# A change to a kernel

A Trainium2 kernel in raw Bass. Each change is traced through the code before it is run; then its result is given, and at the end why.

## The inputs

From the reference program:

~~~python
D_MODEL = 1024
BATCH = 1
SEQ = 1024
DEPTH = 1
DEC_BATCH = 8
DEC_SEQ = 16
PAST_LEN = 1024
CHUNK = 64
Q_BLOCK = 128
HGRN_DK = 128
HGRN_DV = 128
HGRN_HEADS = D_MODEL // HGRN_DK
DIFF_DH = 64
DIFF_HEADS = D_MODEL // (2 * DIFF_DH)
DIFF_SCALE = DIFF_DH ** -0.5
MEM_LEN = 256
MEM_HEADS = 4
MEM_DH = D_MODEL // MEM_HEADS
REL_BUCKETS = 32
REL_MAX_DIST = 128
D_FF = 256 * ((8 * D_MODEL // 3 + 255) // 256)
FFN_CONV = 3
N_BRANCH = 3
BRANCH_W = D_MODEL
RMS_EPS = 1e-6
IN_WIDTHS = (HGRN_HEADS * HGRN_DK, HGRN_HEADS * HGRN_DK, HGRN_HEADS * HGRN_DV, HGRN_HEADS * HGRN_DV,
             DIFF_HEADS * 2 * DIFF_DH, DIFF_HEADS * 2 * DIFF_DH, DIFF_HEADS * 2 * DIFF_DH,
             MEM_HEADS * MEM_DH, N_BRANCH * D_MODEL)
IN_COLS = sum(IN_WIDTHS)
kernel_name = "hybrid_stream_hgrn2_diffattn_step"
_drawn_inputs = setup_inputs
def setup_inputs(seed: int = 0) -> dict:
    key = jax.random.key(seed)
    ks = jax.random.split(key, 32)
    def nrm(k, shape, scale):
        return scale * jax.random.normal(k, shape, jnp.float32)
    return {
        "x_prompt": nrm(ks[0], (BATCH, SEQ, D_MODEL), 1.0),
        "x_sample": nrm(ks[1], (DEC_BATCH, DEC_SEQ, D_MODEL), 1.0),
        "mem_prompt": nrm(ks[2], (BATCH, MEM_LEN, D_MODEL), 1.0),
        "cache_diff_k": nrm(ks[3], (DEPTH, DEC_BATCH, DIFF_HEADS, PAST_LEN, 2 * DIFF_DH), 1.0),
        "cache_diff_v": nrm(ks[4], (DEPTH, DEC_BATCH, DIFF_HEADS, PAST_LEN, 2 * DIFF_DH), 1.0),
        "cache_mem_k": nrm(ks[5], (DEPTH, DEC_BATCH, MEM_HEADS, MEM_LEN, MEM_DH), 1.0),
        "cache_mem_v": nrm(ks[6], (DEPTH, DEC_BATCH, MEM_HEADS, MEM_LEN, MEM_DH), 1.0),
        "state_hgrn": nrm(ks[7], (DEPTH, DEC_BATCH, HGRN_HEADS, HGRN_DK, HGRN_DV), 0.5),
        "state_ffn_conv": nrm(ks[8], (DEPTH, DEC_BATCH, FFN_CONV - 1, 2 * D_FF), 1.0),
        "rel_bias": nrm(ks[9], (REL_BUCKETS, DIFF_HEADS), 0.5),
        "hgrn_lb_logits": nrm(ks[10], (DEPTH + 1, HGRN_HEADS * HGRN_DK), 1.0),
        "norm_attn": 1.0 + nrm(ks[11], (DEPTH, D_MODEL), 0.05),
        "w_in": nrm(ks[12], (DEPTH, D_MODEL, IN_COLS), D_MODEL ** -0.5),
        "hgrn_onorm": 1.0 + nrm(ks[13], (DEPTH, HGRN_DV), 0.05),
        "diff_lambda": nrm(ks[14], (DEPTH, 4, DIFF_DH), 0.1),
        "diff_subln": 1.0 + nrm(ks[15], (DEPTH, 2 * DIFF_DH), 0.05),
        "mem_norm": 1.0 + nrm(ks[16], (DEPTH, D_MODEL), 0.05),
        "w_mem_kv": nrm(ks[17], (DEPTH, D_MODEL, 2 * MEM_HEADS * MEM_DH), D_MODEL ** -0.5),
        "w_branch": nrm(ks[18], (DEPTH, N_BRANCH, BRANCH_W, D_MODEL), BRANCH_W ** -0.5),
        "w_out": nrm(ks[19], (DEPTH, D_MODEL, D_MODEL), D_MODEL ** -0.5),
        "norm_ffn": 1.0 + nrm(ks[20], (DEPTH, D_MODEL), 0.05),
        "w_up": nrm(ks[21], (DEPTH, D_MODEL, 2 * D_FF), D_MODEL ** -0.5),
        "conv_w": nrm(ks[22], (DEPTH, FFN_CONV, 2 * D_FF), FFN_CONV ** -0.5),
        "conv_b": nrm(ks[23], (DEPTH, 2 * D_FF), 0.02),
        "w_down": nrm(ks[24], (DEPTH, D_FF, D_MODEL), D_FF ** -0.5),
        "norm_final": 1.0 + nrm(ks[25], (D_MODEL,), 0.05),
    }
def setup_inputs(seed=0):
    import zlib
    import numpy as np
    out = dict(_drawn_inputs(seed))
    spreads = {}
    factors = {'hgrn_onorm': 3.449, 'conv_b': 4.292, 'diff_subln': 3.769, 'cache_mem_k': 2.784}
    for name, (base, spread) in spreads.items():
        noise = np.random.default_rng([zlib.crc32(name.encode()), seed]).standard_normal(out[name].shape)
        drawn = base * np.exp(spread * noise) if base else spread * noise
        out[name] = jnp.asarray(drawn.astype(out[name].dtype))
    for name, factor in factors.items():
        out[name] = (out[name] * factor).astype(out[name].dtype)
    return out
~~~

## The kernel

This version passes the check below. Parts that the changes do not touch are left out, as marked.

~~~python
import math
from contextlib import ExitStack
import concourse.bass as bass
from concourse import mybir
F32 = mybir.dt.float32
F32R = mybir.dt.float32r
U32 = mybir.dt.uint32
ALU = mybir.AluOpType
ACT = mybir.ActivationFunctionType
AX = mybir.AxisListType
ds = bass.ds
P = 128
D = 1024
# ... lines 14 to 17 left out
PT = SEQ // P
# ... lines 19 to 33 left out
class Count:
    def __init__(self, eng, sem):
        self.eng, self.sem, self.base, self.k, self.i, self.per = eng, sem, 0, 0, 0, 0
# ... lines 37 to 41 left out
    def done(self, ins):
        self.k += 1
        ins.then_inc(self.sem, 1)
        self.eng.wait_ge(self.sem, self.i * self.per + (self.base + self.k))
class Program:
# ... lines 47 to 53 left out
    def sem(self, name):
        return self.ctx.enter_context(self.nc.semaphore(name))
    def setup(self):
# ... lines 57 to 64 left out
        self.w_dma = [self.sem("weight_landed0"), self.sem("weight_landed1")]
        self.w_hi, self.w_lo = self.sem("weight_hi_ready"), self.sem("weight_lo_ready")
        self.full = self.sem("result_full")
        self.free = [self.sem("group0_free"), self.sem("group1_free")]
        self.cv, self.ca, self.cp = (self.sem(f"{n}_chain") for n in ("dve", "act", "pool"))
# ... lines 70 to 122 left out
    def transposes(self, pe, out, src, nt=NT):
        for t in range(nt):
            last = pe.transpose(out[:, t // TPC, (t % TPC) * P:(t % TPC + 1) * P], src[:, t * P:(t + 1) * P],
# ... lines 126 to 132 left out
def norm_phase(g):
# ... lines 134 to 143 left out
    landed = [g.sem("x_landed0"), g.sem("x_landed1")]
    consts_in, summed, root, rstd, scaled, h_hi, h_lo, lb_sub, lb_exp = (
        g.sem(n) for n in ("norm_consts_in", "x_summed", "x_root", "x_rstd_ready", "x_scaled", "h_hi", "h_lo",
                           "lb_shifted", "lb_exp"))
    base_s = g.sem("base_constants")
    def x_rows(t):
        return g.x["x_prompt"][0, t * P:(t + 1) * P, :] if t < PT else g.x["x_sample"].rearrange("b s d -> (b s) d")
    with nc.Block() as block:
        @block.sync
        def _(sp):
            sp.dma_start(g.ident[:], g.c["ident"]).then_inc(consts_in, 16)
            with nc.allow_non_contiguous_dma(reason="columns of 1024 values"):
                sp.dma_start(gcol[:], columns(g.x["norm_attn"][0])).then_inc(consts_in, 16)
                for n in range(2):
                    sp.dma_start(lbl[:, n, :], columns(g.x["hgrn_lb_logits"][n])).then_inc(consts_in, 16)
# ... lines 159 to 183 left out
        def _(dve):
            dve.memset(g.ones[:], 1.0 / P).then_inc(base_s, 1)
            dve.memset(g.eps[:], EPS).then_inc(base_s, 1)
            dve.sem_inc(g.free[0], 1)
            dve.sem_inc(g.free[1], 1)
            dve.wait_ge(consts_in, 64)
# ... lines 190 to 196 left out
            g.dve.done(dve.tensor_tensor(g.lb[:], lbl[:, 0, :], lbm[:], ALU.mult))
            g.dve.done(dve.tensor_tensor(g.lb1[:], lbl[:, 1, :], lbm[:], ALU.mult))
            g.dve.done(dve.tensor_scalar(g.lb1n[:], g.lb1[:], -1.0, None, ALU.mult))
            for t in range(NT):
# ... lines 201 to 203 left out
                dve.tensor_scalar(xr[:, t % 2, :], xr[:, t % 2, :], rs[:], None, ALU.mult).then_inc(scaled, 1)
# ... lines 205 to 208 left out
                g.freed(dve.tensor_tensor(tmp[:], ps[:, 0:2, :].rearrange("p c (k n) -> p (c k) n", n=P),
                                          gcol[:].unsqueeze(2).to_broadcast([P, KT, P]), ALU.mult), t)
# ... lines 211 to 219 left out
        def _(pe):
            pe.wait_ge(consts_in, 64)
# ... lines 222 to 230 left out
def hgrn_phase(g):
# ... lines 232 to 247 left out
    consts_in, s0_in, out_st, out_ns, out_y = (
        g.sem(n) for n in ("hgrn_consts_in", "sample_states_in", "states_out", "sample_states_out", "y0_out"))
    sc_turn = g.sem("scores_turn")
    out_gt = [g.sem("hgrn_gate0_out"), g.sem("hgrn_gate1_out")]
    (sig, key_r, fg_r, logf_r, b_r, q_r, d_r, e_r, xr_r, xl_r, gs_r, v_r, gt_r, qexp_r, qe_r, dk_r, kexp_r, kd_r, kdr_r,
     vm_r, el_r, st_r, ns_r, sq_r, o_r, rt_r, y1_r, y_r, s0_used, zero_r) = (g.sem(n) for n in (
# ... lines 254 to 269 left out
    with nc.Block() as block:
        @block.sync
        def _(sp):
            sp.dma_start(keep[:], g.c["scan_keep"]).then_inc(consts_in, 16)
            sp.dma_start(masks[:], g.c["level_masks"]).then_inc(consts_in, 16)
            sp.dma_start(srow[:], g.c["stream_rows"]).then_inc(consts_in, 16)
            with nc.allow_non_contiguous_dma(reason="one column"):
                sp.dma_start(onorm[:], columns(g.x["hgrn_onorm"][0])).then_inc(consts_in, 16)
# ... lines 278 to 291 left out
        def _(act):
            act.wait_ge(zero_r, 1)
# ... lines 294 to 355 left out
        def _(dve):
            dve.memset(sc[:], 0.0).then_inc(zero_r, 1)
            dve.memset(st[:, 0, :], 0.0).then_inc(st_r, 1)
            dve.sem_inc(s0_used, 1)
            for stored in (out_y, out_st, out_ns, *out_gt):
                dve.sem_inc(stored, 16)
            dve.wait_ge(consts_in, 64)
            with dve.Fori(0, HEADS) as i:
# ... lines 364 to 367 left out
                dve.tensor_scalar(kk[:], fg[:], lb1n, lb1, ALU.mult, ALU.add).then_inc(key_r, 1)
                dve.wait_ge(key_r, i + 1)
                dve.tensor_scalar(fg[:], fg[:], lb1, lb, ALU.mult, ALU.add).then_inc(fg_r, 1)
                dve.wait_ge(logf_r, i + 1)
                dve.tensor_tensor_scan(bb[:], keep[:], fg[:], 0.0, ALU.mult, ALU.add).then_inc(b_r, 1)
# ... lines 373 to 381 left out
                def right(l):
# ... lines 383 to 386 left out
                    dve.tensor_tensor(x, d, q, ALU.mult).then_inc(xr_r, 1)
                def scores(k, m, nt, before):
# ... lines 389 to 391 left out
                    dve.sem_inc(sc_turn, 1)
# ... lines 393 to 430 left out
                for t in range(PT):
                    dve.wait_ge(st_r, i * PT + (t + 1))
                    dve.scalar_tensor_tensor(st[:, t + 1, :], st[:, t, :], el[:, t:t + 1],
                                             ps[:, t // 4, (t % 4) * P:(t % 4 + 1) * P], ALU.mult, ALU.add)\
                        .then_inc(st_r, 1)
                dve.wait_ge(s0_in, i * 16 + 16)
                dve.tensor_tensor(ns[:], s0[:], el[:, PT:].unsqueeze(2).to_broadcast([P, DEC_B, P]), ALU.mult)\
# ... lines 438 to 442 left out
                dve.scalar_tensor_tensor(d0[:], d0[:], onorm[:], d1[:], ALU.mult, ALU.mult).then_inc(y1_r, 1)
                dve.wait_ge(y1_r, i + 1)
                dve.tensor_tensor(d0[:], d0[:], gs[:], ALU.mult).then_inc(y_r, 1)
        @block.gpsimd
        def _(pool):
            pool.wait_ge(consts_in, 64)
            with pool.Fori(0, HEADS) as i:
                def left(l):
# ... lines 451 to 454 left out
                    pool.tensor_tensor(x, d, k, ALU.mult).then_inc(xl_r, 1)
# ... lines 456 to 459 left out
                pool.tensor_tensor(qe[:], qe[:], qq[:], ALU.mult).then_inc(qe_r, 1)
# ... lines 461 to 467 left out
                pool.tensor_tensor(vm[:], vv[:, SEQ:].unsqueeze(1).to_broadcast([P, DEC_B, P]),
                                   srow[:].unsqueeze(2).to_broadcast([P, DEC_B, P]), ALU.mult).then_inc(vm_r, 1)
# ... lines 470 to 474 left out
                pool.tensor_tensor(kd[:], kd[:], kk[:], ALU.mult).then_inc(kd_r, 1)
        @block.tensor
        def _(pe):
            with pe.Fori(0, HEADS) as i:
# ... lines 479 to 511 left out
                ps = take(R_ST)
                pe.wait_ge(g.free[(g.r + R_KD) % 2], i * (NR // 2) + ((g.r + R_KD) // 2 + 2))
                for t in range(PT):
                    rows = slice(t * P, (t + 1) * P)
                    pe.matmul(ps[:, t // 4, (t % 4) * P:(t % 4 + 1) * P], kdr[:, rows], vv[:, rows],
                              start=True, stop=True)
                pe.wait_ge(vm_r, i + 1)
                for n in range(2):
                    last = pe.matmul(ps[:, 2 + n, :], kdr[:, SEQ:], vm[:, 4 * n:4 * n + 4, :].rearrange("p b n -> p (b n)"),
                                     start=True, stop=True)
                last.then_inc(g.full, 1)
                ps = take(R_O)
                pe.wait_ge(g.free[(g.r + R_L[6]) % 2], i * (NR // 2) + ((g.r + R_L[6]) // 2 + 2))
                pe.wait_ge(qe_r, i + 1)
                pe.wait_ge(st_r, i * PT + PT)
                pe.wait_ge(s0_in, i * 16 + 16)
                for t in range(NT):
                    rows = slice(t * P, (t + 1) * P)
                    o = ps[:, t // TPC, (t % TPC) * P:(t % TPC + 1) * P]
                    last = pe.matmul(o, vv[:, rows], sc[:, rows], start=True, stop=(t == 0))
                    if 0 < t < PT:
                        last = pe.matmul(o, st[:, t, :], qe[:, rows], start=False, stop=True)
                for b in range(DEC_B):
                    last = pe.matmul(o[:, b * DEC_S:(b + 1) * DEC_S], s0[:, b, :],
                                     qe[:, SEQ + b * DEC_S:SEQ + (b + 1) * DEC_S], start=False, stop=(b == DEC_B - 1))
                last.then_inc(g.full, 1)
                ps = take(R_MS)
                pe.wait_ge(sq_r, i + 1)
                for c in range(NC):
                    last = pe.matmul(ps[:, c, 0:CW], g.ones[:], sq[:, c * CW:(c + 1) * CW], start=True, stop=True)
                last.then_inc(g.full, 1)
                pe.wait_ge(g.full, i * NR + (g.r + R_MS + 1))
                pe.wait_ge(ns_r, i + 1)
                pe.sem_inc(s0_used, 1)
    g.r += HEADS * NR
    g.w += HEADS * NW
    ctx.close()
class Results:
    def __init__(self, g, names):
        self.g, self.k, self.n, self.base = g, {n: k for k, n in enumerate(names)}, len(names), g.r
        assert len(self.k) == len(names)
    def full_value(self, n, i):
        return i * self.n + (self.base + self.k[n] + 1)
    def take(self, pe, n, i=0):
        r = self.base + self.k[n]
        pe.wait_ge(self.g.free[r % 2], i * (self.n // 2) + (r // 2 + 1))
        return self.g.psum[r % 2]
    def ready(self, eng, n, i=0):
        eng.wait_ge(self.g.full, self.full_value(n, i))
        return self.g.psum[(self.base + self.k[n]) % 2]
    def freed(self, ins, n):
        ins.then_inc(self.g.free[(self.base + self.k[n]) % 2], 1)
    def wait_freed(self, eng, n, i=0):
        r = self.base + self.k[n]
        eng.wait_ge(self.g.free[r % 2], i * (self.n // 2) + (r // 2 + 2))
def flat(ap):
    return ap.rearrange("p a n -> p (a n)")
def diff_phase(g):
    nc = g.nc
    ctx = ExitStack()
    qq, kk, vr, ot, sq, gt, qn, kn, vt = (g.sb(n, [P, ROWS], ctx=ctx) for n in (
        "diff_q", "diff_k", "diff_v_rows", "diff_out", "diff_squares", "diff_gate", "next_q", "next_k", "next_v"))
    kr = vt
    pb = g.sb("probs", [P, 4, ROWS], ctx=ctx)
    wb = g.sb("weights", [P, 2, ROWS], ctx=ctx)
    wt = g.sb("weights_t", [P, 2, ROWS], ctx=ctx)
    kc = g.sb("cached_k", [P, 2, PAST // P, P], ctx=ctx)
    vc = g.sb("cached_v", [P, 4, PAST // P, P], ctx=ctx)
    hbp = g.sb("head_bias_prompt", [P, 2 * P], ctx=ctx)
    hbs = g.sb("head_bias_sample", [P, 2, 2 * P], ctx=ctx)
    qb = g.sb("query_blocks", [P, DEC_B, 2 * DEC_S], ctx=ctx)
    orow = g.sb("sample_out_rows", [P, 2, P], ctx=ctx)
    msum = g.sb("map_sum", [P, P // 2], ctx=ctx)
    nm, sm, cf = (g.sb(n, [P, 2, 2], ctx=ctx) for n in ("row_max", "row_sum", "row_factor"))
    nlam, sgn, subl = (g.sb(n, [P, 1], ctx=ctx) for n in ("minus_lambda", "row_sign", "subln_col"))
    chid, shid = wb[:, 0, 0:2 * P], wb[:, 1, 0:2 * P].rearrange("p (g n) -> p g n", g=2)
    toep = wt[:, 0, 0:HEADS * DEC_S].rearrange("p (h n) -> p h n", h=HEADS)
    dl = wt[:, 1, 0:4 * DH].rearrange("p (a b n) -> p a b n", a=2, b=2)
    lsum, mrow = nm[:, 0, :], nm[:, 1, :]
    table, hot, brow = kk[0:BUCKETS, 0:HEADS], qq[0:BUCKETS, 0:NREL], vr[0:HEADS, 0:NREL]
    bp = vc[:, 0:2].rearrange("p a t n -> p (a t n)").rearrange("p (h n) -> p h n", h=HEADS)
    bn = vc[:, 2]
    bs = kc[:].rearrange("p a t n -> p (a t n)").rearrange("p (h g n) -> p h g n", h=HEADS, g=2)
    consts_in, brow_out, bias_in, near_r, tables_out, lam_r, lexp_r, zero_r = (g.sem(n) for n in (
        "diff_consts_in", "bias_row_out", "bias_in", "bias_tables_ready", "bias_tables_out", "lambda_products",
        "lambda_exp", "diff_zeroed"))
    kc_in, vc_in = [g.sem(f"cached_k{n}_in") for n in range(2)], [g.sem(f"cached_v{n}_in") for n in range(4)]
    hbp_in, hbs_in = g.sem("head_bias_prompt_in"), g.sem("head_bias_sample_in")
    out_k, out_v, out_y, out_gt = (g.sem(n) for n in ("diff_k_out", "diff_v_out", "y1_out", "diff_gate_out"))
    (over_r, nm_r, w_r, sq_r, ln_r, rs_r, y_r, gt_r) = (g.sem(n) for n in (
        "next_head_copied", "row_max_ready", "weights_ready", "diff_squares_ready", "diff_log_ready",
        "diff_rstd_ready", "y1_ready", "diff_gate_ready"))
    NQ = PT
    NW = 4
    first = 3
    before = Results(g, ["BR", "Q", "K", "V"])
    g.r += before.n
    R = Results(g, ["S0", "VT", "S1", "KR", "S2", "T0", "S3", "T1", "S4", "T2", "S5", "T3", "S6", "T4", "S7", "T5",
                    "T6", "T7", "KT0", "T8", "KT1", "KT2", "KT3", "SL0", "KT4", "KT5", "KT6", "KT7", "PT0", "SL1",
                    "OS0", "PT1", "G", "OS1", "OC", "MS"])
    assert R.n % 2 == 0
    riders = dict(zip(("VT", "KR", "T0", "T1", "T2", "T3", "T4", "T5", "T6", "KT4", "G", "MS"),
                      [(p, c) for p in range(4) for c in range(NC)]))
    Q_LAST, K_LAST, V_LAST = "T0", "T3", "T6"
    def rides(n, last):
        return n in riders and not (last and riders[n][0] < 3)
    def bank(n):
        return 3 if n in ("VT", "KR", "MS") else 2
    def keys(t):
        return (t + 1) * P
    kd = g.x["cache_diff_k"][0]
    vd = g.x["cache_diff_v"][0]
    tabs = g.s["head_bias"]
    with nc.Block() as block:
        @block.sync
        def _(sp):
            sp.dma_start(table, g.x["rel_bias"]).then_inc(consts_in, 16)
            sp.dma_start(hot, g.c["bucket_hot"]).then_inc(consts_in, 16)
            sp.dma_start(chid, g.c["chunk_hidden"]).then_inc(consts_in, 16)
            sp.dma_start(shid, g.c["stream_hidden"]).then_inc(consts_in, 16)
            sp.dma_start(mrow, g.c["map_rows"]).then_inc(consts_in, 16)
            sp.dma_start(msum[:], g.c["map_sum"]).then_inc(consts_in, 16)
            sp.dma_start(wt[:, 1, 0:4 * DH], g.x["diff_lambda"].rearrange("a b n -> a (b n)").to_broadcast([P, 4 * DH]))\
                .then_inc(consts_in, 16)
            with nc.allow_non_contiguous_dma(reason="one column"):
                sp.dma_start(subl[:], columns(g.x["diff_subln"][0])).then_inc(consts_in, 16)
            g.load_w(sp, g.w_in(W_DV), 2)
            before.wait_freed(sp, "BR")
            row = g.s["bias_row"]
            sp.dma_start(row, brow.unsqueeze(1).to_broadcast([HEADS, P, NREL])).then_inc(brow_out, 16)
            sp.wait_ge(brow_out, 16)
            shifted = row.rearrange("h p n -> h (p n)")[:, 127:127 + P * (NREL - 1)]\
                .rearrange("h (p n) -> p h n", n=NREL - 1)
            sp.dma_start(bp, shifted[:, :, 0:2 * P]).then_inc(bias_in, 16)
            for m in range(P // DEC_S):
                rows = slice(m * DEC_S, (m + 1) * DEC_S)
                sp.dma_start(bn[rows, :, :], shifted[0:DEC_S, :, 0:P]).then_inc(bias_in, 16)
                sp.dma_start(toep[rows, :, :], shifted[0:DEC_S, :, P:P + DEC_S]).then_inc(bias_in, 16)
            g.load_w(sp, g.w_in(W_DQ + 1), 3)
            g.load_w(sp, g.w_in(W_DK + 1), 4)
            sp.wait_ge(near_r, 1)
            sp.dma_start(tabs[:, :, 0:2 * P].rearrange("h p n -> p h n"), bp).then_inc(tables_out, 16)
            for n in range(2):
                at = 2 * P * (n + 1)
                sp.dma_start(tabs[:, :, at:at + P].rearrange("h p n -> p h n"), bn).then_inc(tables_out, 16)
                sp.dma_start(tabs[:, :, at + P:at + 2 * P].rearrange("h p n -> p h n"), bs[:, :, n, :])\
                    .then_inc(tables_out, 16)
            sp.wait_ge(tables_out, 80)
            def load_bias(buf, a, h, landed):
                sp.dma_start(buf, tabs[ds(h, 1), :, a:a + 2 * P * (1 if a == 0 else 2)]
                             .rearrange("h p n -> p (h n)")).then_inc(landed, 16)
            load_bias(hbp[:], 0, 0, hbp_in)
            load_bias(hbs[:].rearrange("p g n -> p (g n)"), 2 * P, 0, hbs_in)
            def cached(src, i, b):
                return src[b, ds(i, 1)].rearrange("h (t p) d -> p (h t) d", p=P)
            def load_k(i, b):
                if b >= 2:
                    sp.wait_ge(g.full, R.full_value(f"KT{b - 2}", i))
                sp.dma_start(kc[:, b % 2], cached(kd, i, b)).then_inc(kc_in[b % 2], 16)
            def load_v(i, b):
                sp.dma_start(vc[:, b % 4], cached(vd, i, b)).then_inc(vc_in[b % 4], 16)
            def head(i, following, last=False):
                sp.wait_ge(g.full, i * R.n + R.base)
                load_k(i, 0)
                load_k(i, 1)
                for b in range(4):
                    load_v(i, b)
                g.load_w(sp, following[0], first + 2, i, NW)
                if not last:
                    g.load_w(sp, following[1], first + 3, i, NW)
                for src, name, n, stored in ((vr, "dv", "VT", out_v), (kr, "dk", "KR", out_k)):
                    R.wait_freed(sp, n, i)
                    sp.dma_start(g.o[f"{name}_prompt"][0, 0, ds(i, 1)].rearrange("h (t p) d -> p (h t) d", p=P),
                                 src[:, 0:SEQ].rearrange("p (t d) -> p t d", d=P)).then_inc(stored, 16)
                    sp.dma_start(g.o[f"{name}_sample"][0, :, ds(i, 1)].rearrange("b h s d -> b (h s) d"),
                                 src[:, SEQ:]).then_inc(stored, 16)
# ... lines 688 to 715 left out
        def _(act):
            act.wait_ge(lam_r, 1)
            act.activation(lsum, lsum, ACT.Exp).then_inc(lexp_r, 1)
# ... lines 719 to 724 left out
            act.wait_ge(brow_out, 16)
# ... lines 726 to 815 left out
        def _(dve):
            dve.memset(qb[:], 0.0).then_inc(zero_r, 1)
            dve.sem_inc(out_y, 16)
            dve.sem_inc(out_gt, 16)
            dve.sem_inc(out_v, 32)
            dve.sem_inc(out_k, 32)
            dve.sem_inc(y_r, 1)
            dve.wait_ge(consts_in, 128)
            g.dve.done(dve.tensor_tensor(dl[:, :, 0, :], dl[:, :, 0, :], dl[:, :, 1, :], ALU.mult))
            g.dve.done(dve.tensor_scalar(sgn[:], mrow[:, 1:2], 1.0, None, ALU.mult))
            g.dve.done(dve.tensor_scalar(cf[:, 0, 0:1], mrow[:, 0:1], 1.0, None, ALU.mult))
            dve.tensor_reduce(lsum, dl[:, :, 0, :], AX.X, ALU.add).then_inc(lam_r, 1)
            dve.wait_ge(lexp_r, 1)
            g.dve.done(dve.tensor_tensor(nlam[:], lsum[:, 1:2], lsum[:, 0:1], ALU.subtract))
            g.dve.done(dve.tensor_scalar(nlam[:], nlam[:], -LAMBDA_INIT, None, ALU.add))
            g.dve.done(dve.scalar_tensor_tensor(sgn[:], sgn[:], nlam[:], cf[:, 0, 0:1], ALU.mult, ALU.add))
            g.dve.done(dve.tensor_scalar(subl[:], subl[:], 1.0 - LAMBDA_INIT, None, ALU.mult))
            dve.wait_ge(bias_in, 17 * 16)
            g.dve.done(dve.tensor_tensor(bp, bp, chid.unsqueeze(1).to_broadcast([P, HEADS, 2 * P]), ALU.add))
            for h in range(HEADS):
                for n in range(2):
                    ins = dve.tensor_tensor(
                        bs[:, h, n, :].rearrange("p (b s) -> p b s", s=DEC_S),
                        toep[:, h, :].unsqueeze(1).to_broadcast([P, DEC_B, DEC_S]),
                        shid[:, n, :].rearrange("p (b s) -> p b s", s=DEC_S), ALU.add)
                    if (h, n) == (HEADS - 1, 1):
                        ins.then_inc(near_r, 1)
                    else:
                        g.dve.done(ins)
            dve.wait_ge(near_r, 1)
            def head(i):
                def result(n):
                    return R.ready(dve, n, i)
                def row_max(t):
                    ps = result(f"S{t}").rearrange("p (m a) n -> p m (a n)", m=2)
                    near = slice(max(t - 1, 0) * P, keys(t))
                    w = near.stop - near.start
                    bias = hbp[:, 2 * P - w:2 * P].unsqueeze(1).to_broadcast([P, 2, w])
                    if t == 0:
                        dve.wait_ge(hbp_in, i * 16 + 16)
                    g.dve.done(dve.tensor_tensor(ps[:, :, near], ps[:, :, near], bias, ALU.add))
                    g.dve.done(dve.tensor_reduce(nm[:, t % 2, :], ps[:, :, 0:keys(t)], AX.X, ALU.max))
                    dve.tensor_scalar(nm[:, t % 2, :], nm[:, t % 2, :], -1.0, None, ALU.mult).then_inc(nm_r, 1)
                def join(t):
                    a, b = pb[:, 2 * (t % 2), 0:keys(t)], pb[:, 2 * (t % 2) + 1, 0:keys(t)]
                    R.wait_freed(dve, f"S{t}", i)
                    g.dve.done(dve.reciprocal(cf[:, t % 2, :], sm[:, t % 2, :]))
                    g.dve.done(dve.tensor_scalar(cf[:, t % 2, 1:2], cf[:, t % 2, 1:2], nlam[:], None, ALU.mult))
                    g.dve.done(dve.tensor_scalar(a, a, cf[:, t % 2, 0:1], None, ALU.mult))
                    if t >= 2:
                        dve.wait_ge(g.full, R.full_value(f"T{t - 2}", i))
                    dve.scalar_tensor_tensor(wb[:, t % 2, 0:keys(t)], b, cf[:, t % 2, 1:2], a, ALU.mult, ALU.add)\
                        .then_inc(w_r, 1)
                def cached_kt(b):
                    ps = result(f"KT{b}")
                    R.freed(dve.tensor_copy(pb[:, b % 4, 0:PAST], flat(ps[:, 0:2, :])), f"KT{b}")
                def sample_max(n):
                    ps = flat(result(f"SL{n}"))
                    near = ps[:, PAST - P:ROWS]
                    g.dve.done(dve.tensor_tensor(near, near, hbs[:, n, :], ALU.add))
                    g.dve.done(dve.tensor_reduce(nm[:, n, 0:1], ps[:, 0:ROWS], AX.X, ALU.max))
                    dve.tensor_scalar(nm[:, n, 0:1], nm[:, n, 0:1], -1.0, None, ALU.mult).then_inc(nm_r, 1)
                def sample_factor(n):
                    R.wait_freed(dve, f"SL{n}", i)
                    g.dve.done(dve.reciprocal(cf[:, n, 0:1], sm[:, n, 0:1]))
                    g.dve.done(dve.tensor_tensor(cf[:, n, 0:1], cf[:, n, 0:1], sgn[:], ALU.mult))
                def sample_rows(n):
                    ps = result(f"OS{n}")
                    R.freed(dve.tensor_scalar(orow[:, n, :], ps[:, 0, 0:P], cf[:, n, 0:1], None, ALU.mult), f"OS{n}")
                row_max(0)
                row_max(1)
                for t in range(NQ):
                    join(t)
                    if t < NQ - 2:
                        row_max(t + 2)
                cached_kt(1)
                cached_kt(3)
                dve.wait_ge(hbs_in, i * 16 + 16)
                sample_max(0)
                cached_kt(5)
                sample_factor(0)
                cached_kt(7)
                sample_max(1)
                sample_rows(0)
                sample_factor(1)
                sample_rows(1)
                dve.wait_ge(rs_r, i + 1)
                dve.scalar_tensor_tensor(ot[:], ot[:], subl[:], sq[:], ALU.mult, ALU.mult).then_inc(y_r, 1)
            with dve.Fori(0, HEADS) as i:
                g.dve.loop(i, 5 * NQ + 2 * 4)
                head(i)
            g.dve.end(HEADS)
        @block.gpsimd
        def _(pool):
# ... lines 910 to 914 stand in the diff
                copy(kk[:, 0:SEQ], kn[:, 0:SEQ], i, 2)
            def hand_over_samples(i):
                copy(kk[:, SEQ:], kn[:, SEQ:], i, 3)
                for m in range(2):
                    half = slice(m * DH, (m + 1) * DH)
                    copy(qb[half, :, m * DEC_S:(m + 1) * DEC_S],
                         qn[half, SEQ:].rearrange("p (b n) -> p b n", n=DEC_S), i, 4 + m)
            g.rest_w(pool, 2)
            before.wait_freed(pool, "K")
            pool.wait_ge(zero_r, 1)
            hand_over_prompt(0)
            hand_over_samples(0)
            g.rest_w(pool, 3)
            g.rest_w(pool, 4)
            with pool.Fori(0, HEADS - 1) as i:
                g.rest_w(pool, first + 2, i, NW)
                g.rest_w(pool, first + 3, i, NW)
                pool.wait_ge(g.full, R.full_value("S7", i))
                R.wait_freed(pool, K_LAST, i)
                hand_over_prompt(i + 1)
                g.rest_w(pool, first + 4, i, NW)
                pool.wait_ge(g.full, R.full_value("SL1", i))
                hand_over_samples(i + 1)
                g.rest_w(pool, first + 5, i, NW)
            g.rest_w(pool, first + 2, HEADS - 1, NW)
        @block.tensor
        def _(pe):
            pe.wait_ge(consts_in, 128)
            ps = before.take(pe, "BR")
            pe.matmul(ps[0:HEADS, 0, 0:NREL], table, hot, start=True, stop=True).then_inc(g.full, 1)
            for j, n in enumerate("QKV"):
                w = g.w_parts(pe, j)
                g.gemm_t(pe, before.take(pe, n), w, (g.hhi, g.hlo)).then_inc(g.full, 1)
            def head(i, last=False):
                def take(n):
                    ps = R.take(pe, n, i)
                    if rides(n, last):
                        p, c = riders[n]
                        wh, wl = g.w_parts(pe, first + (0 if last else p), i, NW)
                        cols = slice(c * CW, (c + 1) * CW)
                        o = ps[:, bank(n), 0:CW]
                        for k in range(KT):
                            pe.matmul(o, wh[:, k, :], g.hhi[:, k, cols], start=(k == 0), stop=False)
                            pe.matmul(o, wh[:, k, :], g.hlo[:, k, cols], start=False, stop=False)
                            rider = pe.matmul(o, wl[:, k, :], g.hhi[:, k, cols], start=False, stop=(k == KT - 1))
                        return ps, rider
                    return ps, None
                def scores(t):
                    ps, _ = take(f"S{t}")
                    ps = ps.rearrange("p (m a) n -> p m a n", m=2)
                    for m in range(2):
                        half = slice(m * DH, (m + 1) * DH)
                        for a in range(0, keys(t), 512):
                            w = min(512, keys(t) - a)
                            ins = pe.matmul(ps[:, m, a // 512, 0:w], qq[half, t * P:(t + 1) * P], kk[half, a:a + w],
                                            start=True, stop=True)
                    ins.then_inc(g.full, 1)
                def turn(t):
                    ps, _ = take(f"T{t}")
                    if t < NQ:
                        pe.wait_ge(w_r, i * NQ + (t + 1))
                        for n in range(t + 1):
                            ins = pe.transpose(ps[:, n // 4, (n % 4) * P:(n % 4 + 1) * P],
                                               wb[:, t % 2, n * P:(n + 1) * P], g.ident[:])
                    if t:
                        R.wait_freed(pe, f"T{t - 1}", i)
                        for n in range(t):
                            rows = slice(n * P, (n + 1) * P)
                            ins = pe.matmul(ps[:, 3, 0:P], vr[:, rows], wt[:, (t - 1) % 2, rows], start=(n == 0),
                                            stop=(n == t - 1))
                    ins.then_inc(g.full, 1)
                def cached_kt(b):
                    ps, _ = take(f"KT{b}")
                    pe.wait_ge(kc_in[b % 2], i * 64 + 16 * (b // 2 + 1))
                    for n in range(PAST // P):
                        ins = pe.transpose(ps[:, n // 4, (n % 4) * P:(n % 4 + 1) * P], kc[:, b % 2, n, :], g.ident[:])
                    ins.then_inc(g.full, 1)
                def sample_scores(n):
                    ps, _ = take(f"SL{n}")
                    for b in (0, 1, 2, 3):
                        R.wait_freed(pe, f"KT{4 * n + b}", i)
                        rows = slice(b * 32, (b + 1) * 32)
                        for a in range(2):
                            pe.matmul(ps[rows, a, :], qb[:, 4 * n + b, :], pb[:, b, a * 512:(a + 1) * 512],
                                      start=True, stop=True)
# ... lines 1000 to 1016 left out
                pe.wait_ge(over_r, i * 5 + 5)
# ... lines 1018 to 1058 left out
def mem_phase(g):
# ... lines 1060 to 1072 left out
    consts_in, kc_in, vc_in, sq_r, root_r, scaled, tmp_r, mhi_r, mlo_r, zero_r, qp_r = (g.sem(n) for n in (
        "mem_consts_in", "cached_mem_k_in", "cached_mem_v_in", "mem_squares", "mem_root", "mem_scaled", "mem_tmp",
        "mem_hi_ready", "mem_lo_ready", "mem_zeroed", "mem_query_blocks_ready"))
    shift_r, exp_r, probs_r, s_shift_r, s_exp_r, s_probs_r, out_mk, out_mv, out_y, y_r = (g.sem(n) for n in (
# ... lines 1077 to 1082 left out
    with nc.Block() as block:
        @block.sync
        def _(sp):
            sp.dma_start(rows, g.x["mem_prompt"][0].rearrange("(t p) d -> p t d", p=P)).then_inc(consts_in, 16)
            with nc.allow_non_contiguous_dma(reason="columns of 1024 values"):
                sp.dma_start(gcol[:], columns(g.x["mem_norm"][0])).then_inc(consts_in, 16)
# ... lines 1089 to 1091 left out
            def head(i, following):
# ... lines 1093 to 1095 left out
                for b in range(DEC_B):
                    for buf, src, landed in ((kc, "cache_mem_k", kc_in), (vc, "cache_mem_v", vc_in)):
                        sp.dma_start(buf[:, b], g.x[src][0, b, ds(i, 1)].rearrange("h (t p) d -> p (h t) d", p=P))\
# ... lines 1099 to 1108 left out
        def _(act):
            act.wait_ge(consts_in, 32)
# ... lines 1111 to 1117 left out
            act.wait_ge(zero_r, 1)
# ... lines 1119 to 1171 left out
        def _(dve):
            dve.memset(qp[:], 0.0).then_inc(zero_r, 1)
            for stored in (out_y, out_mk, out_mv):
                dve.sem_inc(stored, 16)
            dve.wait_ge(consts_in, 32)
            dve.wait_ge(root_r, 1)
            g.dve.done(dve.reciprocal(mx[:, 0:MT], mx[:, 0:MT]))
            for t in range(MT):
                dve.tensor_scalar(rows[:, t, :], rows[:, t, :], mx[:, t:t + 1], None, ALU.mult).then_inc(scaled, 1)
            for t in range(MT):
                cols = slice(t * P, (t + 1) * P)
                ps = pre.ready(dve, f"N{t}")
                pre.freed(dve.tensor_tensor(tmp[:, :, cols], flat(ps[:, 0:2, :]).rearrange("p (k n) -> p k n", n=P),
                                            gcol[:].unsqueeze(2).to_broadcast([P, KT, P]), ALU.mult), f"N{t}")
# ... lines 1186 to 1188 left out
            with dve.Fori(0, MH) as i:
# ... lines 1190 to 1196 left out
                def normalize(n, blocks, p, sm, ready):
# ... lines 1198 to 1200 left out
                    dve.tensor_tensor(p, p, sm[:, 0:blocks].unsqueeze(2).to_broadcast([P, blocks, MEM]), ALU.mult)\
# ... lines 1202 to 1305 left out
def merge_phase(g, ahi, alo, mt):
# ... lines 1307 to 1312 left out
    y_in = [g.sem("y0_in"), g.sem("y1_in")]
    g_in = [g.sem("gate0_in"), g.sem("gate1_in")]
    yhi_r, ylo_r, gated, added = (g.sem(n) for n in ("y_hi_ready", "y_lo_ready", "gated_ready", "merged_added"))
# ... lines 1316 to 1321 left out
    with nc.Block() as block:
# ... lines 1323 to 1360 left out
        def _(dve):
            dve.sem_inc(gated, 1)
            dve.sem_inc(gated, 1)
            for n in range(3):
# ... lines 1365 to 1371 left out
                with dve.Fori(0, LOOPS) as i:
                    for c in range(2):
# ... lines 1374 to 1378 left out
                        R.freed(dve.tensor_tensor(tiles(out), ps[:, 0:NC, 0:CW], tiles(gt[:, c, :]), ALU.mult), "AB"[c])
                        R.wait_freed(dve, "AB"[c], i)
                        dve.sem_inc(gated, 1)
        @block.gpsimd
        def _(pool):
            pool.sem_inc(added, 2)
# ... lines 1385 to 1404 left out
def out_phase(g, ahi, alo, mt):
# ... lines 1406 to 1412 left out
    x_in = [g.sem("x_columns0_in"), g.sem("x_columns1_in")]
    consts_in, mhi_r, mlo_r, x2_r, sq_r, rs_r, h_tmp, h_hi, h_lo = (g.sem(n) for n in (
# ... lines 1415 to 1420 left out
    with nc.Block() as block:
        @block.sync
        def _(sp):
            with nc.allow_non_contiguous_dma(reason="columns of 1024 values"):
                sp.dma_start(gcol[:], columns(g.x["norm_ffn"][0])).then_inc(consts_in, 16)
# ... lines 1426 to 1464 left out
        def _(dve):
# ... lines 1466 to 1468 left out
            dve.wait_ge(consts_in, 16)
            dve.wait_ge(rs_r, 1)
            def normed(k):
                if k >= 2:
                    dve.wait_ge(h_lo, k - 1)
                dve.scalar_tensor_tensor(tmp[:, k % 2, :], mt[:, k, :], gcol[:, k:k + 1], rs[:], ALU.mult, ALU.mult)\
# ... lines 1475 to 1516 left out
class Pair:
    def __init__(self, n0, i=0):
        self.n0, self.i = n0, i
    def wait(self, eng, sem, per, k, back=0):
        const = (self.n0 - back) * per + k
        if const > 0:
            eng.wait_ge(sem, self.i * (2 * per) + const)
def ffn_phase(g, ahi, alo, xt):
# ... lines 1525 to 1542 left out
    dst = g.sb("down_stage", [P, 2, D], ctx=ctx)
    dhi, dlo = (g.sb(n, [P, 2, D], F32R, ctx=ctx) for n in ("down_hi", "down_lo"))
    srows = flat(dst[:])[:, 0:Q4 * P]
    consts_in, zero_r, pad_r, c0_r, c1_r, c2_r, silu_r, a_r, hi_r, lo_r, new_r, dhi_r, dlo_r = (
        g.sem(n) for n in (
            "conv_rows_in", "up_zeroed", "pads_ready", "tap0_done", "tap1_done", "tap2_done", "ffn_silu_ready",
            "ffn_product_ready", "ffn_hi_ready", "ffn_lo_ready", "new_conv_ready", "down_hi_ready", "down_lo_ready"))
    orow_out = [g.sem("new_conv0_out"), g.sem("new_conv1_out")]
    d_in = [g.sem("down0_in"), g.sem("down1_in")]
    def orow_of(q):
        return flat((dst, g.wst)[q % 2][:])[0:NN, 0:Q4 * P]
# ... lines 1554 to 1569 left out
    with nc.Block() as block:
        @block.sync
        def _(sp):
            for q in range(4):
# ... lines 1574 to 1576 left out
                sp.dma_start(srows[0:NST, :], g.x["state_ffn_conv"][0].rearrange("b j n -> (b j) n")[:, cols])\
                    .then_inc(consts_in, 16)
                sp.dma_start(srows[NST:NST + 3, :], g.x["conv_w"][0][:, cols]).then_inc(consts_in, 16)
                sp.dma_start(srows[NST + 3:NV, :], g.x["conv_b"][:, cols]).then_inc(consts_in, 16)
# ... lines 1581 to 1587 left out
            def down(i):
                for f in range(2):
# ... lines 1590 to 1593 left out
                    sp.dma_start(dst[:, f, :], wd[ds(i * (2 * P) + f * P, P), :]).then_inc(d_in[f], 16)
# ... lines 1595 to 1605 left out
        def _(act):
# ... lines 1607 to 1639 left out
            def round_down(i):
                for f in range(2):
                    act.wait_ge(d_in[f], i * 16 + 16)
                    act.activation(dhi[:, f, :], dst[:, f, :], ACT.Copy).then_inc(dhi_r, 1)
            g.w = w_head
            act.wait_ge(zero_r, 2)
# ... lines 1646 to 1672 left out
        def _(dve):
            for half in range(2):
                dve.memset(ext[half][:, 0:PAD], 0.0).then_inc(zero_r, 1)
            def taps(n0, i, f, f0, half):
                pr = Pair(n0, i)
                for j, sem in ((1, c1_r), (2, c2_r)):
                    pr.wait(dve, (c0_r, c1_r)[j - 1], 2, half + 1)
                    dve.scalar_tensor_tensor(cb[half][:, 0:CONV], ext[half][:, j:j + CONV],
                                             column(half, f0 + f, i, NST + j), cb[half][:, 0:CONV],
                                             ALU.mult, ALU.add).then_inc(sem, 1)
                    yield
            def product(n0, i):
# ... lines 1685 to 1687 left out
                dve.tensor_tensor(cb[1][:, 0:CONV], cb[0][:, 0:CONV], cb[1][:, 0:CONV], ALU.mult).then_inc(a_r, 1)
# ... lines 1689 to 1721 left out
        def _(pool):
# ... lines 1723 to 1737 left out
            def down(i):
                for f in range(2):
                    pool.wait_ge(dhi_r, i * 2 + (f + 1))
                    pool.tensor_tensor(dlo[:, f, :], dst[:, f, :], dhi[:, f, :].bitcast(F32), ALU.subtract)\
# ... lines 1742 to 1762 left out
        def _(pe):
            for q in range(4):
                pe.wait_ge(consts_in, 48 * (q + 1))
# ... lines 1766 to 1813 left out
def final_phase(g, xt):
# ... lines 1815 to 1820 left out
    consts_in, sq_r, used, rs_r, y_r = (g.sem(n) for n in (
        "final_consts_in", "x3_squares_ready", "x3_squares_used", "x3_rstd_ready", "y_columns_ready"))
    y_out = [g.sem("y_rows0_out"), g.sem("y_rows1_out")]
    R = Results(g, ["MS"] + [f"Y{t}" for t in range(NT)])
    with nc.Block() as block:
        @block.sync
        def _(sp):
            with nc.allow_non_contiguous_dma(reason="columns of 1024 values"):
                sp.dma_start(gcol[:], columns(g.x["norm_final"])).then_inc(consts_in, 16)
            for t in range(NT):
                R.wait_freed(sp, f"Y{t}")
                dst = g.o["y_prompt"][0, t * P:(t + 1) * P, :] if t < PT else \
                    g.o["y_sample"].rearrange("b s d -> (b s) d")
                sp.dma_start(dst, rows[:, t % 2, :]).then_inc(y_out[t % 2], 16)
# ... lines 1835 to 1852 left out
        def _(dve):
            dve.wait_ge(consts_in, 16)
            dve.wait_ge(rs_r, 1)
            for k in range(KT):
                dve.scalar_tensor_tensor(xt[:, k, :], xt[:, k, :], gcol[:, k:k + 1], rs[:], ALU.mult, ALU.mult)\
# ... lines 1858 to 1958 left out
~~~

## The check

Each version is built for the chip and then run in the instruction-level simulator with its race detector on. The run must end, and the outputs must be finite and agree with the reference within bounds. A version can fail by a data race, a semaphore race, a deadlock, NaN or inf, wrong values, a read of memory that it has not written, or a refusal by the build. The simulator fills memory that was never written with NaN and refuses most reads of bytes that still belong to an earlier tile.

## Change 1, to the kernel above

~~~diff
--- before.py
+++ after.py
@@ -908,7 +908,7 @@
         @block.gpsimd
         def _(pool):
             def copy(dst, src, i, k):
-                pool.tensor_scalar(dst, src, 1.0, None, ALU.mult).then_inc(over_r, 1)
+                pool.tensor_tensor(dst, src, src, ALU.max).then_inc(over_r, 1)
                 pool.wait_ge(over_r, i * 5 + k)
             def hand_over_prompt(i):
                 copy(qq[:], qn[:], i, 1)
~~~

### Trace

1. The diff has one hunk, the body of `copy` in the diff phase's Pool block. `pool.tensor_scalar(dst, src, 1.0, None, ALU.mult)` becomes `pool.tensor_tensor(dst, src, src, ALU.max)`. The increment `.then_inc(over_r, 1)` and the wait `pool.wait_ge(over_r, i * 5 + k)` stay. The buffers touched through it are `qq`, `kk` and `qb` (written) and `qn` and `kn` (read), all in SBUF. No PSUM bank, shape or index is altered.

2. Value. The old form gives x times 1.0; the new form gives max(x, x). For every finite x, both signs and zero included, the larger of x and x is x. `qq`, `kk`, `qn` and `kn` come from `g.sb(n, [P, ROWS], ctx=ctx)` and `qb` from `g.sb("query_blocks", [P, DEC_B, 2 * DEC_S], ctx=ctx)`, all with no dtype argument, while rounded ones elsewhere pass `F32R` explicitly; source and destination of each copy come from the same kind of call. The dtype default of `g.sb` is in left-out lines, but the old instruction had the same source and destination dtypes, so any conversion on writing is common to both forms.

3. Shapes of the five calls, with SEQ = 1024 and ROWS covering the sample columns as well.
 - k = 1: `qq[:]` and `qn[:]` are both [128, ROWS].
 - k = 2: `kk[:, 0:SEQ]` and `kn[:, 0:SEQ]` are both [128, 1024].
 - k = 3: `kk[:, SEQ:]` and `kn[:, SEQ:]` are both [128, 128].
 - k = 4: `qb[0:64, :, 0:16]` is [64, 8, 16], and `qn[0:64, SEQ:]` rearranged with n = 16 is [64, 8, 16].
 - k = 5: the same on partitions 64 to 127 with columns 16 to 32.
 The second input is the first one again, so the inputs always agree with each other and with the output.

4. Is a two-input elementwise operation legal on Pool here? The same engine already runs `pool.tensor_tensor(vm[:], ..., ALU.mult)` with a partition dim and two free dims, and `pool.tensor_tensor(dlo[:, f, :], ..., ALU.subtract)`. `ALU.max` is the one new operator; it is an ordinary member of the operator enum, used as a reduce operator in `row_max`. The Trainium skill's GPSIMD page names elementwise add, mul and max on a tile as work that either engine can be given, with Pool slower. No operand is in PSUM, which Pool may not reach. Both inputs start on the same partition, 0 or 64, so no mismatch of quadrants arises between them.

5. Semaphore count. Trip 0, before the loop: `hand_over_prompt(0)` raises `over_r` to 1 and 2 with waits for 1 and 2; `hand_over_samples(0)` goes to 3, 4, 5. In the loop at i = 0 the calls use head 1: waits 6, 7, then 8, 9, 10. A middle trip, i = 3, is head 4: 21 to 25. The last, i = 6, is head 7: 36 to 40. Each call has exactly one increment of 1, attached to the engine instruction. The consumer's `pe.wait_ge(over_r, i * 5 + 5)` asks 40 for head 7, which is reached. The numbers are those of one increment per call, as in the old form.

6. Could the second read of `src` open a race? It reads the very bytes that the first input reads, in the same instruction, and `over_r` is raised only when that instruction completes. The first copies follow `before.wait_freed(pool, "K")` and `pool.wait_ge(zero_r, 1)`; the later ones follow `pool.wait_ge(g.full, R.full_value("S7", i))`, `R.wait_freed(pool, K_LAST, i)` and `R.full_value("SL1", i)`. None of these moved. The writer of `qn` and `kn` is in left-out lines; any ordering it takes from `over_r` still sees the completion of all reads.

7. Neighbours on Pool. After each copy Pool waits for its own increment, so the next Pool instruction starts with the copy landed on all eight cores. `g.rest_w` behind it is untouched.

8. Does a slower copy or port contention matter? A two-input Pool operation costs about 2.6 cycles an element, and the Trainium skill's SBUF page says Pool and VectorE lock each other out of a shared port pair for an instruction's length. That is a delay with an end: it makes later waits longer, and no wait in the block depends on time. VectorE never needs a Pool instruction to finish while itself holding the pair across instructions. No deadlock follows.

9. Weighing. Nothing found changes a value, a count, a shape or an order. The riskiest new access is the second read of `qn[half, SEQ:]` at partition 64; it is the same bytes as the first input, covered by the `R.full_value("SL1", i)` and `K_LAST` waits and closed by `.then_inc(over_r, 1)`. The residue of doubt is a builder rule on `ALU.max` for Pool, which no printed line suggests. The forecast is that the version passes, somewhat slower.

Verdict before the run: it passes the check (chance of passing: 96 in 100).

### Result

The version was refused by the build.

~~~text
AssertionError: tensor_tensor on nc.gpsimd: max with in0 dt.float32, in1 dt.float32 and out dt.float32 has no Pool-engine datapath: with a floating-point out the Pool engine runs only pow, or add, subtract and mult on floating-point inputs (neuron-cc: NCC_IBIR766 "the Pool engine only supports pow/add/subtract/mult for float TensorTensor", or NCC_IXCG966 / NCC_IXCG083 when in0 is a 32- or 64-bit integer); use nc.vector.tensor_tensor
  line 908, in diff_phase: @block.gpsimd
  line 925, in _: hand_over_prompt(0)
  line 914, in hand_over_prompt: copy(qq[:], qn[:], i, 1)
  line 911, in copy: pool.tensor_tensor(dst, src, src, ALU.max).then_inc(over_r, 1)
~~~

## Trying a fix

Step 4 of the trace found the instruction but cleared it, taking `ALU.max` in `row_max`, a VectorE reduce, as a precedent for Pool. The message names the Pool `tensor_tensor` in `copy`, reached from `hand_over_prompt(0)` with `qq[:]` and `qn[:]`. Both inputs and the output are float32, and for a floating-point output Pool runs only pow, or add, subtract and mult on floating-point inputs. The one changed line set it off, and all five copies of a head go through it. The other printed Pool `tensor_tensor` lines with a visible operator use mult or subtract. A repair has to supply a two-input operation that Pool has and that returns x. Add and subtract of `src` with itself do not, so the second input must be a constant. `g.ones` holds 1/P, so a column of 1.0 is needed, written before the copies. Moving the copies to VectorE, as the message suggests, would rearrange the waits of another engine.

~~~diff
--- before.py
+++ after.py
@@ -584,5 +584,5 @@
     msum = g.sb("map_sum", [P, P // 2], ctx=ctx)
     nm, sm, cf = (g.sb(n, [P, 2, 2], ctx=ctx) for n in ("row_max", "row_sum", "row_factor"))
-    nlam, sgn, subl = (g.sb(n, [P, 1], ctx=ctx) for n in ("minus_lambda", "row_sign", "subln_col"))
+    nlam, sgn, subl, unit = (g.sb(n, [P, 1], ctx=ctx) for n in ("minus_lambda", "row_sign", "subln_col", "copy_unit"))
     chid, shid = wb[:, 0, 0:2 * P], wb[:, 1, 0:2 * P].rearrange("p (g n) -> p g n", g=2)
     toep = wt[:, 0, 0:HEADS * DEC_S].rearrange("p (h n) -> p h n", h=HEADS)
@@ -815,4 +815,5 @@
         @block.vector
         def _(dve):
+            g.dve.done(dve.memset(unit[:], 1.0))
             dve.memset(qb[:], 0.0).then_inc(zero_r, 1)
             dve.sem_inc(out_y, 16)
@@ -908,6 +909,11 @@
         @block.gpsimd
         def _(pool):
-            def copy(dst, src, i, k):
-                pool.tensor_tensor(dst, src, src, ALU.max).then_inc(over_r, 1)
+            def copy(dst, src, i, k, part=slice(0, P)):
+                factor = unit[part, :]
+                if k >= 4:
+                    factor = factor.unsqueeze(2).to_broadcast([DH, DEC_B, DEC_S])
+                else:
+                    factor = factor.to_broadcast([P, (ROWS, SEQ, P)[k - 1]])
+                pool.tensor_tensor(dst, src, factor, ALU.mult).then_inc(over_r, 1)
                 pool.wait_ge(over_r, i * 5 + k)
             def hand_over_prompt(i):
@@ -919,5 +925,5 @@
                     half = slice(m * DH, (m + 1) * DH)
                     copy(qb[half, :, m * DEC_S:(m + 1) * DEC_S],
-                         qn[half, SEQ:].rearrange("p (b n) -> p b n", n=DEC_S), i, 4 + m)
+                         qn[half, SEQ:].rearrange("p (b n) -> p b n", n=DEC_S), i, 4 + m, half)
             g.rest_w(pool, 2)
             before.wait_freed(pool, "K")
~~~

Pool already runs a float mult with a broadcast input, and x times 1.0 is exact. `g.dve.done` makes VectorE wait for the column before the memset that raises `zero_r`, and Pool waits for `zero_r` before its first copy, so the column is ordered. `over_r` still rises once per copy. New risks are four more bytes per partition, the broadcast of a [P, 1] column, and one more `g.dve` count before the loop, where others already stand. All look small. Chance of passing: 90 in 100.

The patched version passed the check.

The run confirms that Pool accepts the five copies as a float mult by a broadcast column, with correct outputs and no race; the patched version was not run on a chip. The patch cures the fault. It gives up max and the second read of `src`, and VectorE now waits for the `unit` memset before clearing `qb`. "so a column of 1.0 is needed" is too strong: add or subtract with zeros also returns x. "A repair has to supply a two-input operation" is too strong as well: putting back the one-input `pool.tensor_scalar` gives the kernel above, which passes, though it takes the change back.

## Why change 1 failed

The rule that decides the case comes from the message: an operator of a Pool `tensor_tensor` is judged together with the dtypes, and max is not among those it runs with a floating-point output. Before the change, `copy` used `tensor_scalar` with `ALU.mult`, a different instruction with an operator that the builder took. Shapes, values and semaphore counts play no part.

On a chip. The build refuses this version, so no program exists and nothing reaches a chip.

The trace in hindsight. Step 4 went wrong. It wrote that the skill page "names elementwise add, mul and max on a tile as work that either engine can be given, with Pool slower". The row of the GPSIMD page puts VectorE under use and GPSIMD under don't use, so it gives no licence for max on Pool. The `ALU.max` in `row_max` is a `dve.tensor_reduce`, another engine and another instruction.

The operators are what needed checking. The printed Pool `tensor_tensor` calls use `ALU.mult` (`vm`, `kd`, `qe`, and `x` in `left`) and `ALU.subtract` (`dlo`); `ALU.max` appears on no other printed Pool line. That pattern was a warning, though the rule itself is in the message.

Step 9 named the right residue, "a builder rule on `ALU.max` for Pool", and gave it too little weight because no printed line suggested it. Steps 3 and 5 hold: the shapes agree, and five increments per head give 40 after head 7. The patched version keeps those counts and passes.

To carry over. When a change gives a Pool `tensor_tensor` a new operator, check that operator against the dtypes: with a floating-point out, the builder takes only pow, or add, subtract and mult on floating-point inputs. A max that is legal on the Vector engine shows nothing about Pool.
